# A change to a kernel

A Trainium2 kernel in Tile. Each change is traced through the code before it is run; then its result is given, and at the end why.

## The inputs

From the reference program:

~~~python
D_MODEL = 1024
BATCH = 1
SEQ = 512
DEPTH = 1
HEAD_DIM = 64
SSD_HEADS = 16
SSD_GROUPS = 2
SSD_STATE = 128
SSD_CONV = 4
SSD_CHUNK = 128
SSD_WIDTH = SSD_HEADS * HEAD_DIM
SSD_BC_WIDTH = SSD_GROUPS * SSD_STATE
SSD_XBC_WIDTH = SSD_WIDTH + 2 * SSD_BC_WIDTH
FOX_HEADS = 16
FOX_WIDTH = FOX_HEADS * HEAD_DIM
Q_BLOCK = 128
MIX_WIDTH = SSD_WIDTH + FOX_WIDTH
D_FF = 2816
FFN_CONV = 3
NORM_EPS = 1e-6
Z_END = SSD_WIDTH
XBC_END = Z_END + SSD_XBC_WIDTH
DT_END = XBC_END + SSD_HEADS
Q_END = DT_END + FOX_WIDTH
K_END = Q_END + FOX_WIDTH
V_END = K_END + FOX_WIDTH
IN_COLS = V_END + FOX_HEADS
PLE_DIM = 256
EPS = 1e-6
RET_HEADS = 4
RET_DK = 128
RET_DV = 128
RET_CHUNK = 128
SWA_HEADS = 8
SWA_KV_HEADS = 2
SWA_GROUP = SWA_HEADS // SWA_KV_HEADS
SWA_HD = 64
WINDOW = 128
N_GROUPS = 4
EXPERTS_PER_GROUP = 8
N_EXPERTS = N_GROUPS * EXPERTS_PER_GROUP
EXPERT_FF = 256
TOP_K = 2
RET_QK = RET_HEADS * RET_DK
RET_V = RET_HEADS * RET_DV
SWA_Q = SWA_HEADS * SWA_HD
def setup_inputs(seed=0):
    out = dict(first_inputs(seed))
    for name, value in second_inputs(seed + 1).items():
        if name != "x":
            out[name + "_2"] = value
    return out
def setup_inputs(seed=0):
    import zlib
    import numpy as np
    out = dict(_drawn_inputs(seed))
    spreads = {}
    factors = {'fox_q_norm_w': 6.348,
     'fox_k_norm_w': 5.681,
     'ffn_conv_b': 2.714,
     'mix_norm_g_2': 3.065,
     'ret_gn_g_2': 5.331,
     'ret_gn_b_2': 5.211,
     'q_norm_g_2': 8.0,
     'k_norm_g_2': 6.74,
     'attn_sinks_2': 115.165,
     'ffn_norm_g_2': 2.806,
     'b_router_group_2': 18.085,
     'b_router_expert_2': 6.475,
     'ple_gate_norm_g_2': 38.424,
     'ple_norm_g_2': 125.081}
    for name, (base, spread) in spreads.items():
        noise = np.random.default_rng([zlib.crc32(name.encode()), seed]).standard_normal(out[name].shape)
        drawn = base * np.exp(spread * noise) if base else spread * noise
        out[name] = jnp.asarray(drawn.astype(out[name].dtype))
    for name, factor in factors.items():
        out[name] = (out[name] * factor).astype(out[name].dtype)
    return out
~~~

## The kernel

This version passes the check below. Parts that the changes do not touch are left out, as marked.

~~~python
import math
from contextlib import ExitStack, contextmanager, nullcontext
import numpy as np
import concourse.bass as bass
import concourse.tile as tile
from concourse import mybir
F32 = mybir.dt.float32
F32R = mybir.dt.float32r
BF16 = mybir.dt.bfloat16
I32 = mybir.dt.int32
AF = mybir.ActivationFunctionType
OP = mybir.AluOpType
AX = mybir.AxisListType
PSUM = bass.MemoryType.PSUM
DRAM = bass.MemoryType.DRAM
T = 512
NT = 4
D = 1024
KB = 8
EPS = 1e-6
# ... lines 21 to 23 left out
DFF = 2816
FF_TILES = 22
FF_HALF = 11
RQ0, RK0, RV0, RG0, SQ0, SK0, SV0, GR0, GS0 = 0, 512, 1024, 1536, 2048, 2560, 2688, 2816, 3840
N_EXP = 32
SLOTS = 64
RING = (2, 3)
# ... lines 31 to 37 stand in the diff
    k, f = w.shape
    return np.ascontiguousarray(w.reshape(k // 128, 128, f // 128, 128).transpose(2, 1, 0, 3).reshape(f // 128, 128, k))
def _tiles_b(w, n=256):
    k, f = w.shape
    return np.ascontiguousarray(w.reshape(k // 128, 128, f // n, n).transpose(2, 1, 0, 3).reshape(f // n, 128, k // 128 * n))
def _constants():
    c = {}
# ... lines 45 to 49 left out
    lg = np.log1p(-np.exp2(-5.0 - np.arange(4)))
    diff = i[None, :] - i[:, None]
    dm = np.where(diff[None] >= 0, np.exp(np.maximum(diff, 0)[None] * lg[:, None, None]), 0.0) * 128 ** -0.5
    c["retmask"] = dm.transpose(1, 0, 2).reshape(128, 512)
    c["retzeta"] = (np.exp((127 - i)[:, None] * lg[None]) * 128 ** -0.5)
    c["retxi"] = np.tile(np.exp((i + 1)[None, :] * lg[:, None]).reshape(1, 512), (128, 1))
# ... lines 56 to 61 left out
    c["eidx"] = np.tile(np.arange(32)[None, :], (128, 1))
# ... lines 63 to 75 left out
def _prepare(inp):
# ... lines 77 to 95 left out
    a["wout2"] = _tiles_b(g["w_out_2"][0])
    gap = np.zeros((D, 4), np.float32)
    a["wr"] = _tiles_b(np.concatenate([g["w_router_group_2"][0], gap, g["w_router_expert_2"][0]], axis=1), 40)[0]
# ... lines 99 to 117 left out
    rows = [
# ... lines 119 to 137 left out
class Chip:
    def __init__(self, tc, ctx, a, dbg=None):
        self.tc, self.nc, self.ctx, self.a = tc, tc.nc, ctx, a
        self.dbg = dbg or (lambda *_: None)
        self.n = 0
        self.const = ctx.enter_context(tc.tile_pool(name="const", bufs=1))
        self.base = ctx.enter_context(tc.tile_pool(name="ring", bufs=1))
        self.use_rings()
        self.engines = "sv"
        self.small = ctx.enter_context(tc.tile_pool(name="small", bufs=2))
        self.psum = ctx.enter_context(tc.tile_pool(name="psum", bufs=1, space=PSUM))
        self.dram = ctx.enter_context(tc.tile_pool(name="dram", bufs=1, space=DRAM))
    def name(self, s):
        self.n += 1
        return f"{s}_{self.n}"
    def acc(self):
        return self.psum.tile([128, 512], F32, name=self.name("acc"), tag="acc", bufs=4)
    def aux(self):
        return self.psum.tile([128, 512], F32, name=self.name("aux"), tag="aux", bufs=4)
    def sm(self, shape, dt=F32, tag=None, bufs=None, pool=None):
        return (pool or self.small).tile(shape, dt, name=self.name(tag), tag=tag, bufs=bufs)
    def split(self, hi, lo, src, engines="sv"):
        nc = self.nc
        if engines[0] == "s":
            nc.scalar.activation(hi, src, AF.Copy)
        else:
            nc.vector.tensor_copy(hi, src)
        (nc.vector if engines[1] == "v" else nc.gpsimd).tensor_tensor(lo, src, hi.bitcast(F32), op=OP.subtract)
    def weights(self, src, engines=None):
        cols = src.shape[-1]
        return self.split_weights(self.fetch(src), engines, cols)
    def fetch(self, src, queue=None):
        raw = self.raw()
        (queue or self.nc.sync).dma_start(raw[:, :src.shape[-1]], src)
        return raw
    def split_weights(self, raw, engines=None, cols=1024):
# ... lines 174 to 176 left out
    def split_tiles(self):
        ring, n = next(self.pairs)
        return tuple(ring.tile([128, 1024], F32R, name=self.name("w" + k), tag="w" + k, bufs=n) for k in "hl")
    def raw(self):
        ring, n = next(self.raws)
        return ring.tile([128, 1024], F32, name=self.name("wr"), tag="wr", bufs=n)
# ... lines 183 to 186 left out
        p = p or self.tc.alloc_tile_pool(name=self.name("ring"), bufs=1)
        self.use_rings(*beside, (p, nr, n))
        return p
    def less_ring(self, p, beside=()):
        self.use_rings(*beside)
        p.release()
    def mm3(self, out, a, b, start, stop):
        mm = self.nc.tensor.matmul
        mm(out, a[0], b[0], start=start, stop=False)
        mm(out, a[0], b[1], start=False, stop=False)
        mm(out, a[1], b[0], start=False, stop=stop)
    def proj_a(self, xt, src, eat):
        k = src.shape[-1] // 128
        ps = self.acc()
        w = self.weights(src)
        for kb in range(k):
# ... lines 203 to 205 left out
    def proj_halves(self, xt, srcs, eat):
        ws = [self.weights(src) for src in srcs]
        ps = [self.acc() for _ in srcs]
# ... lines 209 to 217 left out
    def proj_b(self, xt, src, eat, n=256):
        k = src.shape[-1] // n
        per = 1024 // n
        ws = []
        for k0 in range(0, k, per):
            ws.append(self.weights(src[:, k0 * n:min(k, k0 + per) * n]))
        self.proj_b_loaded(xt, lambda kb: (ws[kb // per], (kb % per) * n), k, eat, n)
    def proj_bt(self, xt, srcs, eat, n=256, raws=()):
# ... lines 226 to 228 left out
        ws = [[self.split_weights(raws.pop(0), "sg") if raws else self.weights(src[:, k0 * n:min(k, k0 + per) * n])
               for k0 in range(0, k, per)] for src in srcs]
        for tp in range(NT // 2):
            ps = [self.acc().rearrange("p (a b) -> p a b", a=2) for _ in srcs]
            for ti in range(2):
                t = 2 * tp + ti
                xb = _block(xt, t)
                for i in range(len(srcs)):
                    for kb in range(k):
                        w, o = ws[i][kb // per], (kb % per) * n
                        self.mm3(ps[i][:, ti], (xb[0][:, kb], xb[1][:, kb]),
                                 (w[0][:, o:o + n], w[1][:, o:o + n]), kb == 0, kb == k - 1)
                    eat(t, i, ps[i][:, ti])
    def proj_b_loaded(self, xt, wsel, k, eat, n=256):
        for tp in range(NT // 2):
            ps = self.acc().rearrange("p (a b) -> p a b", a=2)
            for ti in range(2):
                t = slice((2 * tp + ti) * 128, (2 * tp + ti) * 128 + 128)
                for kb in range(k):
                    w, o = wsel(kb)
# ... lines 249 to 259 stand in the diff
        v.tensor_scalar(y.bitcast(I32), t.bitcast(I32), -1.0, float(0x5F3759DF), op0=OP.mult, op1=OP.add)
        for k in (1.0, -2.0, 16.0):
            if sh == [128, 1]:
                v.scalar_tensor_tensor(t, y, y, ms, op0=OP.mult, op1=OP.mult)
            else:
                v.tensor_tensor(t, y, y, op=OP.mult)
                v.tensor_tensor(t, t, ms, op=OP.mult)
            v.scalar_tensor_tensor(y, t, -3.0 * k * k, y, op0=OP.add, op1=OP.mult)
        v.tensor_scalar(y, y, -1.0 / 8192, None, op0=OP.mult)
        return y
    def row(self, key, pool, tag="row", t=None):
        o, n = ROWS_OFF[key]
        if t is None:
            t = pool.tile([128, n], F32, name=self.name(key), tag=tag, bufs=1)
        self.nc.sync.dma_start(t, self.a["rows"][:, o:o + n].to_broadcast([128, n]))
        return t
    def transpose(self, out, src, rows=128):
        self.nc.tensor.transpose(out, src, self.ident[:rows, :rows])
    def normalize(self, xt_, wrow, out, scratch, n=D):
        nc = self.nc
        ss = self.sm([128, 1], tag="nss")
        nc.scalar.activation(scratch, xt_, AF.Square, accum_out=ss)
# ... lines 282 to 300 left out
    def columns(self):
# ... lines 302 to 304 left out
        self.rows = self.const.tile([128, 108], F32, name="rows")
# ... lines 306 to 313 left out
    return [pool.tile([128, k, T], F32R, name=c.name(tag + s), tag=tag + s, bufs=1) for s in "hl"]
def first_mixer(c, xt, zraws):
    tc, nc, a = c.tc, c.nc, c.a
    v, s, pe = nc.vector, nc.scalar, nc.tensor
    xpool = c.tc.alloc_tile_pool(name="x", bufs=1, side="right")
# ... lines 319 to 329 left out
    ps = c.acc()
    for kb in range(KB):
# ... lines 332 to 335 left out
    ps = c.aux()
# ... lines 337 to 345 left out
    s.activation(u, u, AF.Exp, scale=-1.0)
# ... lines 347 to 364 left out
    ps = c.aux()
# ... lines 366 to 370 left out
        ps = c.aux()
# ... lines 372 to 381 left out
    with tc.tile_pool(name="ssd", bufs=1) as p:
# ... lines 383 to 459 left out
                xd = p.tile([128, 8, 64], F32, name=c.name("xd"), tag="xd", bufs=2)
# ... lines 461 to 484 left out
    c.engines = "sv"
    with tc.tile_pool(name="fox", bufs=1) as p:
# ... lines 487 to 584 left out
    c.engines = "sv"
# ... lines 586 to 588 left out
def add_product(c, x, xt, src, done=None):
    for n in range(2):
        c.proj_b(xt, src(n), residual(c, x, n))
    def eat(t, i, ps):
        o = x[t][:, 512 + i * 256:768 + i * 256]
        c.nc.vector.tensor_tensor(o, ps, o, op=OP.add)
        if i and done:
            done(t)
    c.proj_bt(xt, [src(2), src(3)], eat)
def residual(c, x, n):
    def eat(tp, ps):
        for ti in range(2):
            o = x[2 * tp + ti][:, n * 256:n * 256 + 256]
            c.nc.vector.tensor_tensor(o, ps[:, ti], o, op=OP.add)
    return eat
def resplit(c, xt, src, kbs):
    for kb in kbs:
        c.split(xt[0][:, kb, :], xt[1][:, kb, :], src[:, kb, :])
class Norm:
    def __init__(self, c, x, xt, w, work, tag="xn", bufs=3):
        self.c, self.x, self.xt, self.w = c, x, xt, w
        self.scratch = lambda: c.sm([128, D], tag=tag, bufs=bufs, pool=work)
    def block(self, t):
        xn = self.scratch()
        self.c.normalize(self.x[t], self.w, xn, xn)
        self.c.to_xt(xn, _block(self.xt, t))
def ffn(c, x, xt, follow):
    tc, nc, a = c.tc, c.nc, c.a
    v, s = nc.vector, nc.scalar
    extra = c.more_ring(*EXTRA)
    ring = (extra, *EXTRA)
    more = c.more_ring(0, FFN_SPLIT, beside=[ring])
    with tc.tile_pool(name="ffn", bufs=1) as p:
# ... lines 622 to 652 left out
def second_mixer(c, x, xt, xtp, xpool, extra):
    tc, nc, a = c.tc, c.nc, c.a
    v, s, pe = nc.vector, nc.scalar, nc.tensor
    p0 = tc.alloc_tile_pool(name="mix2", bufs=1)
    xd = c.dram.tile([NT, 128, D], F32, name="xd")
# ... lines 658 to 667 left out
    with tc.tile_pool(name="ret", bufs=1) as p:
# ... lines 669 to 744 left out
    p1 = tc.alloc_tile_pool(name="mix2b", bufs=1)
# ... lines 746 to 748 left out
    with tc.tile_pool(name="swa", bufs=1) as p:
# ... lines 750 to 770 left out
        for src, ss, n, tg in ((kk, kss, 8, "kr"), (q, qss, 32, "qr2")):
# ... lines 772 to 779 left out
        pk = c.aux()
# ... lines 781 to 803 left out
        def values(t, g, pb, nb):
# ... lines 805 to 814 left out
            tmp = p.tile([64, 4, 128], F32, name=c.name("sot"), tag="sot", bufs=1)
# ... lines 816 to 820 left out
        for t in range(NT):
# ... lines 822 to 824 left out
            for g in range(2):
                pb = p.tile([128, 4, 256], F32, name=c.name("spb"), tag="spb", bufs=2)
                nm = c.sm([128, 4], tag="snm")
                den = c.sm([128, 4], tag="sden")
                es = c.sm([128, 4], tag="ses")
                nss = []
                for hh in range(4):
# ... lines 832 to 836 left out
                    v.tensor_tensor_reduce(ns[:, :nk], sc[:, :nk], sbias[:, h * 256 + 256 - nk:h * 256 + 256],
                                           scale=-1.0, scalar=nsink[:, h:h + 1], op0=OP.add, op1=OP.min,
                                           accum_out=nm[:, hh:hh + 1])
                    s.activation(pb[:, hh, :nk], ns[:, :nk], AF.Exp, scale=-1.0, bias=nm[:, hh:hh + 1],
                                 accum_out=den[:, hh:hh + 1])
# ... lines 842 to 858 left out
    with tc.tile_pool(name="merge", bufs=1) as p:
# ... lines 860 to 863 left out
        xr2, xs2 = ([p.tile([128, 4, T], F32R, name=n + k) for k in "hl"] for n in ("xr2", "xs2"))
# ... lines 865 to 875 left out
        for i in range(KB // 2):
            w = c.weights(a["w_swa_o_2"][i])
            for j in range(2):
# ... lines 879 to 881 left out
                ps = c.acc()
                for kb in range(4):
                    o = slice(j * 512 + kb * 128, j * 512 + kb * 128 + 128)
                    c.mm3(ps, (w[0][:, o], w[1][:, o]), (xs2[0][:, kb, :], xs2[1][:, kb, :]), kb == 0, kb == 3)
                v.tensor_tensor(gs[f], gs[f], ps, op=OP.mult)
                v.tensor_tensor(gsum[:, f], gsum[:, f], gs[f], op=OP.add)
        xt = _xt_tiles(c, xtp, "xt")
        resplit(c, xt, gsum, range(KB))
    gp.release()
    p1.release()
    p0.release()
    c.less_ring(extra)
    xpool = tc.alloc_tile_pool(name="x2", bufs=1, side="right")
    x = residual_tiles(c, xpool)
# ... lines 896 to 902 stand in the diff
        self.c, self.rings, self.n = c, [], 0
    def add(self, pool, tag, n):
        self.rings += [(pool, tag, n)] * n
    def tile(self, dt=F32):
        pool, tag, n = self.rings[self.n % len(self.rings)]
        self.n += 1
        return pool.tile([128, 1024], dt, name=self.c.name("wc"), tag=tag, bufs=n)
    def fetch(self, src, queue=None):
        w = self.tile()
# ... lines 912 to 923 stand in the diff
        c, p, r = self.c, self.p, 64 * self.n
        ps = c.acc()
        for kb in range(KB):
            for i in range(self.n):
                c.nc.tensor.matmul(ps[self.half(i)], xg(kb, i), self.wu[kb // 2][i][:, kb % 2 * 512:kb % 2 * 512 + 512],
                                   start=kb == 0, stop=kb == KB - 1)
        self.hid = p.tile([r, 256], F32, name=c.name("hid"), tag="hid", bufs=2)
        c.nc.scalar.activation(self.hid, ps[:r, 0:256], AF.Silu)
        c.nc.vector.tensor_tensor(self.hid, self.hid, ps[:r, 256:512], op=OP.mult)
    def turn(self):
        c, p, r = self.c, self.p, 64 * self.n
        pt = c.aux()
        for j in range(2):
            c.transpose(pt[:, j * r:j * r + r], self.hid[:, j * 128:j * 128 + 128], r)
        self.hT = p.tile([128, 2, r], F32, name=c.name("hT"), tag="hT", bufs=2)
        c.nc.vector.tensor_copy(self.hT, pt[:, :2 * r].rearrange("p (j n) -> p j n", j=2))
    def down(self):
        c, r = self.c, 64 * self.n
        ps = [c.acc() for _ in range(2)]
        for j in range(2):
            for n in range(2):
                for i in range(self.n):
                    c.nc.tensor.matmul(ps[n][self.half(i)], self.hT[:, j, self.half(i)],
                                       self.wd[j][i][:, n * 512:n * 512 + 512], start=j == 0, stop=j == 1)
        c.nc.scalar.activation(self.rows[:, :512], ps[0][:r], AF.Copy)
        c.nc.vector.tensor_copy(self.rows[:, 512:], ps[1][:r])
        return self.rows
def overflow(c, x, routing, slot, wt, extra, pled, out):
# ... lines 952 to 956 left out
    some = nc.values_load(extra[0:1, 1:2], min_val=0, max_val=1, skip_runtime_bounds_check_because="0 or 1")
    wgu, wdn = a["wgu"].rearrange("e p c -> (e p) c"), a["wdn"].rearrange("e p c -> (e p) c")
    with tc.For_i(0, some, 1):
        ring = c.more_ring(2, 5)
# ... lines 961 to 963 left out
        hf = [_hf_tile(c, routing.p, t) for t in range(NT)]
        w = c.row("n_ffn2", p)
        for t in range(NT):
            xi = c.sm([128, D], tag="x3", bufs=1, pool=p)
            nc.sync.dma_start(xi, routing.xd[t])
            xn = c.sm([128, D], tag="x3n", bufs=1, pool=p)
# ... lines 970 to 972 left out
        xt = BlockTiles(c, routing.p)
        ple = p.tile([128, NT, D], F32, name="ople")
        r = []
        for t in range(NT):
            nc.sync.dma_start(ple[:, t], pled[t])
            xn = c.sm([128, D], tag="x3n", bufs=1, pool=p)
            ss = c.sm([128, 1], tag="nss")
# ... lines 980 to 992 left out
def more_rounds(c, p, ring, x, hf, rel, wt, iota, wgu, wdn, rounds):
    tc, nc = c.tc, c.nc
    v, s, pe = nc.vector, nc.scalar, nc.tensor
    chunks = Chunks(c)
    chunks.add(ring, "wr", 2)
    chunks.add(ring, "wh", 5)
    with tc.For_i(0, rounds * N_EXP * SLOTS, N_EXP * SLOTS) as r:
        with tc.For_i(0, N_EXP, 1) as e:
            ohe = p.tile([128, NT, SLOTS], F32R, name="ohe")
            ohw = p.tile([SLOTS, NT, 128], F32, name="ohw")
            for t in range(NT):
                o = p.tile([128, 2, SLOTS], F32, name="ohe0")
                for k in range(2):
                    v.tensor_scalar(o[:, k], iota[:, :SLOTS], rel[:, k, t:t + 1], None, op0=OP.is_equal)
                v.tensor_tensor(ohe[:, t], o[:, 0], o[:, 1], op=OP.add)
                for k in range(2):
                    v.tensor_scalar(o[:, k], o[:, k], wt[:, k, t:t + 1], None, op0=OP.mult)
                v.tensor_tensor(o[:, 0], o[:, 0], o[:, 1], op=OP.add)
                ps = c.aux()
                c.transpose(ps[:SLOTS, :128], o[:, 0])
                s.copy(ohw[:, t], ps[:SLOTS, :128])
            v.tensor_scalar(rel, rel, float(SLOTS), None, op0=OP.subtract)
            xg = p.tile([128, KB, SLOTS], F32, name="xge")
            for kb in range(KB):
                ps = c.aux()
                for t in range(NT):
                    for k in range(2):
                        pe.matmul(ps[:, :SLOTS], hf[t][:, k, kb * 128:kb * 128 + 128], ohe[:, t],
# ... lines 1021 to 1027 stand in the diff
            for t in range(NT):
                for n in range(2):
                    ps = c.acc()
                    ns = slice(n * 512, n * 512 + 512)
                    pe.matmul(ps, ohw[:, t], y[:, ns], start=True, stop=True)
                    v.tensor_tensor(x[t][:, ns], x[t][:, ns], ps, op=OP.add)
def _hf_tile(c, p, t):
    return p.tile([128, 2, D], F32R, name=c.name("hf"), tag=f"hf{t}", bufs=1)
class BlockTiles:
    def __init__(self, c, p):
        self.make = lambda t: _hf_tile(c, p, t).rearrange("p x (k n) -> p x k n", k=KB)
        self.tiles = {}
# ... lines 1040 to 1043 left out
class Routing:
    def __init__(self, c, x):
        tc, nc, a = c.tc, c.nc, c.a
        v = nc.vector
        self.c, self.x = c, x
        self.p = p = tc.alloc_tile_pool(name="moe", bufs=1, side="right")
        self.ring = tc.alloc_tile_pool(name="ring2", bufs=1, side="right")
        self.rp = rp = tc.alloc_tile_pool(name="route", bufs=1, side="right")
        o0 = CONST_OFF["iota64"][0]
        self.cst = p.tile([128, 288], F32, name="cst3")
        nc.sync.dma_start(self.cst, a["const"][:, o0:o0 + 288])
        self.hf = [_hf_tile(c, p, t) for t in range(NT)]
        self.wr = rp.tile([128, KB, 40], F32, name="wr")
        nc.sync.dma_start(self.wr, a["wr"].rearrange("p (k e) -> p k e", k=KB))
        v.tensor_tensor(self.wr, self.wr, c.col("n_ffn2", 0, KB)[:, :, None].to_broadcast([128, KB, 40]), op=OP.mult)
        self.rb = rp.tile([128, 40], F32, name="rb40")
        v.memset(self.rb[:, 4:8], NEG)
# ... lines 1061 to 1067 stand in the diff
        self.onesb = p.tile([128, 128], BF16, name="onesb")
        v.memset(self.onesb, 1.0)
        self.m = [self.sm([NT, 5], f"m{k}") for k in range(2)]
        self.o = [self.sm([NT, 5, 8], f"o{k}") for k in range(2)]
        self.oh = self.sm([2, NT, 4, 8], "oh")
        self.both = self.sm([NT, 32], "rboth", BF16)
# ... lines 1074 to 1118 stand in the diff
            v.tensor_reduce(m, vals, axis=AX.X, op=OP.max)
            v.tensor_tensor(o, vals, m[:, :, :, None].to_broadcast([128, n, 5, 8]), op=OP.is_ge)
            i = sm([5, 8], "ti")
            flat = lambda x: x.rearrange("p t g e -> p (t g) e")
            v.scalar_tensor_tensor(flat(i), eidx[:, None, :8].to_broadcast([128, 5 * n, 8]), 64.0, flat(o),
                                   op0=OP.subtract, op1=OP.mult)
            im = sm([5], "tm")
            v.tensor_reduce(im, i, axis=AX.X, op=OP.min)
            v.tensor_tensor(o, i, im[:, :, :, None].to_broadcast([128, n, 5, 8]), op=OP.is_equal)
            return o
        o = [top(0, self.lg[:, tt])]
        rest = sm([5, 8], "rest")
        v.scalar_tensor_tensor(rest, o[0], -3e38, self.lg[:, tt], op0=OP.mult, op1=OP.add)
        o.append(top(1, rest))
        group = o[0][:, :, 0, 0:4, None].to_broadcast([128, n, 4, 8])
        for k in range(2):
# ... lines 1135 to 1156 stand in the diff
    p, rp, hf, slot, both = routing.p, routing.rp, routing.hf, routing.slot, routing.both
    iota = routing.cst[:, :256]
    xtp.release()
    op = tc.alloc_tile_pool(name="onehot", bufs=1)
    def onehot_tile():
        return op.tile([128, NT, 256], F32R, name=c.name("ohq"), tag="ohq", bufs=1)
    def onehot(oq, t, s4):
        o = op.tile([128, 256], F32, name=c.name("oht"), tag="oht", bufs=1)
        v.tensor_scalar(o, iota, s4[:, 0, t:t + 1], None, op0=OP.is_equal)
        return v.scalar_tensor_tensor(oq[:, t], iota, s4[:, 1, t:t + 1], o, op0=OP.is_equal, op1=OP.add)
    def gather(ps, oq, kbs, ts, whole=()):
        for j, kb in enumerate(kbs):
            ks = slice(kb * 128, kb * 128 + 128)
            for t in ts:
                start, stop = t == 0 and j == 0, t == NT - 1 and j == 1
                if t in whole:
                    pe.matmul(ps[:, j], routing.xn[t][:, ks], oq[:, t].bitcast(F32), start=start, stop=stop)
                    continue
                for k in range(2):
                    pe.matmul(ps[:, j], hf[t][:, k, ks], oq[:, t], start=start and k == 0, stop=stop and k == 1)
    def part(ps):
        return ps.rearrange("p (j n) -> p j n", j=2)
    oq = onehot_tile()
    parts = []
    for t in range(NT):
        onehot(oq, t, slot)
    whole = range(SPLIT, NT)
    for t in range(NT):
        for kb in range(0, KB, 2):
# ... lines 1186 to 1236 stand in the diff
    for k, n in zip("rhl", (RING[0], RING[1], RING[1])):
        chunks.add(c.base, "w" + k, n)
    def slots4(q):
# ... lines 1240 to 1263 stand in the diff
        for t in range(NT):
            o = [p.tile([128, 128], F32, name=c.name("ohw"), tag=tag, bufs=1) for tag in ("ohw", "ohw2")]
            for k in range(2):
                v.tensor_scalar(o[k], iota[:, 128:], s4[:, k, t:t + 1], wt[:, k, t:t + 1], op0=OP.is_equal, op1=OP.mult)
            v.tensor_tensor(o[0], o[0], o[1], op=OP.add)
            ps = c.aux()
            c.transpose(ps[:, :128], o[0])
            v.tensor_scalar(oT[:, t * 128:t * 128 + 128], ps[:, :128], 0.0, None, op0=OP.is_gt)
            v.tensor_reduce(sums[:, t:t + 1], ps[:, :128], axis=AX.X, op=OP.add)
        v.tensor_reduce(w, sums, axis=AX.X, op=OP.add)
    def tail():
        y = last.rows
        xt = BlockTiles(c, moe)
        junk = op.tile([128, D], F32, name="junk", tag="ohq", bufs=1)
        raws, w, pairs, r = [], [], {}, {}
        def fetch(i):
            raws.append(chunks.fetch(a["wpleg"][i // 4][:, i % 4 * 1024:i % 4 * 1024 + 1024], nc.sync if i < 4 else nc.scalar))
        def split(i):
            w.append(gate_weights(c, raws[i], i, [chunks.tile(F32R) for _ in "hl"]))
# ... lines 1283 to 1300 left out
        def end(t):
            for n, ps in enumerate(pairs[t]):
                ns = slice(n * 512, n * 512 + 512)
                v.tensor_tensor(x[t][:, ns], x[t][:, ns], ps, op=OP.add)
        def turn(t):
            c.to_xt(x[t], xt(t))
        def squares(ts):
            ss = c.sm([128, len(ts)], tag="gss")
            for i, t in enumerate(ts):
                s.activation(junk, x[t], AF.Square, accum_out=ss[:, i:i + 1])
            rs = c.rsqrt(ss, 1.0 / D, "gr")
            r.update({t: rs[:, i:i + 1] for i, t in enumerate(ts)})
        def logits(t, n, between=lambda: None):
            ps = c.aux() if n else c.acc()
            gate(c, ps, xt(t), w[4 * n:4 * n + 4], between)
# ... lines 1316 to 1323 stand in the diff
        last.turn()
        split(0)
        last.down()
        for n in range(2):
            half(n)
        pair(0)
        gathered(0, 0, False)
        split(1)
# ... lines 1332 to 1334 left out
        split(2)
        gathered(2, 0, True)
        pair(1)
        turn(0)
        split(3)
# ... lines 1340 to 1347 left out
        ps = {0: logits(0, 0, lambda: turn(1))}
# ... lines 1349 to 1351 left out
        ps[1] = logits(1, 0, lambda: turn(2))
        pair(3)
        end(3)
        split(5)
        ps[2] = logits(2, 0, lambda: turn(3))
        split(6)
        split(7)
# ... lines 1359 to 1362 left out
        ps[3] = logits(3, 0)
        for t in range(2, NT):
            eat(ps[t], t, 0)
        for t in range(NT - 1):
            eat(logits(t, 1), t, 512)
        for o in (0, 256):
# ... lines 1369 to 1383 stand in the diff
            if e == 28:
                late, yh, yl = (chunks.tile(F32R) for _ in range(3))
                ws = p.tile([128, 1], F32, name="wslot")
                turned(late[:, :T], ws)
            if e < COMBINED:
                last.turn()
                if q < 7:
                    dispatch(*nxt, 2 * e4 + 2)
                nc.scalar.dma_start(ydram[e * SLOTS:(e + 2) * SLOTS], last.down())
            if e4 == 2:
                cur = nxt
            if e + 2 == COMBINED:
                yg = [_hf_tile(c, moe, t).bitcast(F32) for t in range(NT)]
                for t in range(NT):
                    for k in range(2):
                        nc.gpsimd.indirect_dma_start(out=yg[t][:, k], out_offset=None, in_=ydram[:, :],
# ... lines 1400 to 1408 stand in the diff
def ple_values(c, p):
    nc, a = c.nc, c.a
    v, s = nc.vector, nc.scalar
    pled = c.dram.tile([NT, 128, D], F32, name="pled")
    w = c.row("n_ple", p)
    hi, lo = (w.rearrange("p (k t) -> p k t", k=2) for w in c.weights(a["pT"]))
    ws = [c.weights(a["wple"][kb]) for kb in range(2)]
    for t in range(NT):
        tb = slice(t * 128, t * 128 + 128)
        o = p.tile([128, D], F32, name=c.name("ple"), tag="ple", bufs=2)
        sq = c.sm([128, 2], tag="pss")
        ss = c.sm([128, 1], tag="pss1")
        for n in range(2):
            ns = slice(n * 512, n * 512 + 512)
            ps = c.acc()
            for kb in range(2):
                c.mm3(ps, (hi[:, kb, tb], lo[:, kb, tb]), (ws[kb][0][:, ns], ws[kb][1][:, ns]), kb == 0, kb == 1)
            s.activation(o[:, ns], ps, AF.Copy)
            s.activation(ps, ps, AF.Square, accum_out=sq[:, n:n + 1])
        v.tensor_reduce(ss, sq, axis=AX.X, op=OP.add)
        r = c.rsqrt(ss, 1.0 / D, "pr")
        nc.gpsimd.tensor_tensor(o, o, w, op=OP.mult)
        s.activation(o, o, AF.Copy, scale=r)
        nc.gpsimd.dma_start(pled[t], o)
    return pled
def gate_weights(c, raw, i, hl=None):
# ... lines 1435 to 1440 left out
def gate(c, ps, xb, w, between=lambda: None, o=0, n=512):
    for kb in range(KB):
# ... lines 1443 to 1446 left out
def gated(c, g, ps, r, x, ple, out, eng=None):
    nc = c.nc
    nc.scalar.activation(g, ps, AF.Sigmoid, scale=r)
# ... lines 1450 to 1452 left out
def emit(tc, a, out, dbg=None, stop=None):
    with ExitStack() as ctx:
# ... lines 1455 to 1457 left out
        x0 = tc.alloc_tile_pool(name="x0", bufs=1, side="right")
# ... lines 1459 to 1467 left out
        xtp = tc.alloc_tile_pool(name="xt", bufs=1)
        xt = _xt_tiles(c, xtp, "xt")
        for t in range(NT):
            xn = c.sm([128, D], tag="xn", bufs=2, pool=x0)
# ... lines 1472 to 1475 left out
        xt = _xt_tiles(c, xtp, "xt")
# ... lines 1477 to 1484 left out
        work = tc.alloc_tile_pool(name="norm", bufs=1, side="right")
        extra = c.more_ring(*EXTRA)
        xf = tc.alloc_tile_pool(name="xf", bufs=1)
        xt = _xt_tiles(c, xf, "xf")
        resplit(c, xt, mixf, range(KB))
        norm = Norm(c, x, _xt_tiles(c, xtp, "xt"), c.row("n_ffn", work), work)
# ... lines 1491 to 1496 left out
        xt, extra = ffn(c, x, norm.xt, lambda: Norm(c, x, _xt_tiles(c, xtp, "xt"), c.row("n_mix2", work), work))
# ... lines 1498 to 1500 left out
        xpool, x, routing, pled = second_mixer(c, x, xt, xtp, xpool, extra)
# ... lines 1502 to 1517 left out
~~~

## The check

Each version is built for the chip and then run in the instruction-level simulator with its race detector on. The run must end, and the outputs must be finite and agree with the reference within bounds. A version can fail by a data race, a semaphore race, a deadlock, NaN or inf, wrong values, a read of memory that it has not written, or a refusal by the build. The simulator fills memory that was never written with NaN and refuses most reads of bytes that still belong to an earlier tile. Tile gives a tile its slot at its first write; tiles of one tag take their slots in the order in which the code first writes them, while other ready work may be reordered; a deadlock over slots is found when the kernel is built.

## Change 1, to the kernel above

~~~diff
--- before.py
+++ after.py
@@ -31,7 +31,8 @@
 EXTRA = (2, 2)
 FFN_SPLIT = 1
 RING2 = 15
-RING3 = 5
+RING3 = 3
+RING4 = 2
 SPLIT = 2
 COMBINED = 30
 def _tiles_a(w):
@@ -249,11 +250,16 @@
                     self.mm3(ps[:, ti, :n], (xt[0][:, kb, t], xt[1][:, kb, t]),
                              (w[0][:, o:o + n], w[1][:, o:o + n]), kb == 0, kb == k - 1)
             eat(tp, ps)
-    def rsqrt(self, ss, scale, tag="rs", pool=None):
+    def rsqrt(self, ss, scale, tag="rs", pool=None, more=None):
         v = self.nc.vector
         sh = list(ss.shape)
         ms = self.sm(sh, F32, tag + "m", pool=pool)
-        v.tensor_scalar(ms, ss, scale, EPS, op0=OP.mult, op1=OP.add)
+        if more is None:
+            v.tensor_scalar(ms, ss, scale, EPS, op0=OP.mult, op1=OP.add)
+        else:
+            m0 = self.sm(sh, F32, tag + "0", pool=pool)
+            v.tensor_scalar(m0, more, scale, EPS, op0=OP.mult, op1=OP.add)
+            v.scalar_tensor_tensor(ms, ss, scale, m0, op0=OP.mult, op1=OP.add)
         y = self.sm(sh, F32, tag + "y", pool=pool)
         t = self.sm(sh, F32, tag + "t", pool=pool)
         v.tensor_scalar(t.bitcast(I32), ms.bitcast(I32), 1, None, op0=OP.logical_shift_right)
@@ -896,7 +902,9 @@
     for t in range(NT):
         nc.sync.dma_start(x[t], xd[t])
     routing = Routing(c, x)
-    add_product(c, x, xt, lambda n: a["wout2"][n], routing.block)
+    for n in range(2):
+        c.proj_b(xt, a["wout2"][n], residual(c, x, n))
+    routing.last(xt, [a["wout2"][n] for n in (2, 3)])
     return xpool, x, routing, pled
 class Chunks:
     def __init__(self, c):
@@ -912,12 +920,12 @@
         (queue or self.c.nc.sync).dma_start(w, src)
         return w
 class Pair:
-    def __init__(self, c, p, chunks, wgu, wdn):
+    def __init__(self, c, p, rows, chunks, wgu, wdn):
         self.c, self.p, self.n = c, p, len(wgu)
         fetch = lambda ws, i: [chunks.fetch(w[:, i * 1024:i * 1024 + 1024]) for w in ws]
         self.wu = [fetch(wgu, i) for i in range(4)]
         self.wd = [fetch(wdn, i) for i in range(2)]
-        self.rows = p.tile([64 * self.n, D], F32, name=c.name("ye"), tag="ye", bufs=2)
+        self.rows = rows.tile([64 * self.n, D], F32, name=c.name("ye"), tag="ye", bufs=2)
     def half(self, i):
         return slice(64 * i, 64 * i + 64)
     def up(self, xg):
@@ -1021,7 +1029,7 @@
                                   start=t == 0 and k == 0, stop=t == NT - 1 and k == 1)
                 s.copy(xg[:, kb], ps[:, :SLOTS])
             rows = bass.ds(e * 128, 128)
-            ex = Pair(c, p, chunks, [wgu[rows]], [wdn[rows]])
+            ex = Pair(c, p, p, chunks, [wgu[rows]], [wdn[rows]])
             ex.up(lambda kb, i: xg[:, kb])
             ex.turn()
             y = ex.down()
@@ -1061,7 +1069,7 @@
         v.tensor_copy(self.rb[:, 0:4], c.srow("rb")[:, 0:4])
         v.tensor_copy(self.rb[:, 8:], c.srow("rb")[:, 4:])
         self.lg = self.sm([NT, 5, 8], "lg")
-        self.pl, self.rs, self.xn, self.ss = {}, {}, {}, self.sm([NT], "rss")
+        self.pl, self.rs, self.xn, self.ee, self.ss = {}, {}, {}, {}, self.sm([2, NT], "rss")
         self.xd = c.dram.tile([NT, 128, D], F32, name="x3d")
         self.strib = p.tile([128, 128], BF16, name="strib")
         v.tensor_tensor(self.strib, c.tri, c.ident, op=OP.subtract)
@@ -1074,45 +1082,95 @@
         self.slot = c.small.tile([128, 2, NT], F32, name="slot", bufs=1)
     def sm(self, shape, tag, dt=F32):
         return self.rp.tile([128] + shape, dt, name=self.c.name(tag), tag=tag)
-    def block(self, t):
-        c, x, rp = self.c, self.x[t], self.rp
-        nc, s = c.nc, c.nc.scalar
-        hT = rp.tile([128, KB, 128], F32, name=c.name("hT"), tag="hT", bufs=2)
-        s.activation(self.hf[t][:, 0], x, AF.Square, accum_out=self.ss[:, t:t + 1])
-        for q in range(0, KB, 4):
+    def last(self, xt, srcs):
+        c, x = self.c, self.x
+        pe, v, s = c.nc.tensor, c.nc.vector, c.nc.scalar
+        ws = [[self.split_chunk(c, src[:, k * 1024:k * 1024 + 1024], src is srcs[-1] and k) for k in range(2)] for src in srcs]
+        hT, acc = {}, {}
+        def turn(t, q):
+            if t not in hT:
+                hT[t] = self.rp.tile([128, KB, 128], F32, name=c.name("hT"), tag="hT", bufs=2)
             ps = c.aux()
             for j in range(4):
-                c.transpose(ps[:, j * 128:j * 128 + 128], x[:, (q + j) * 128:(q + j + 1) * 128])
-            (c.nc.vector.tensor_copy if t == NT - 1 and q else s.copy)(hT[:, q:q + 4], ps.rearrange("p (j t) -> p j t", j=4))
-        self.pl[t] = c.aux()[:, :40]
-        for kb in range(KB):
-            nc.tensor.matmul(self.pl[t], hT[:, kb], self.wr[:, kb], start=kb == 0, stop=kb == KB - 1)
-        if t:
-            self.route(range(2) if t == 1 else range(t, t + 1))
-        s.dma_start(self.xd[t], x)
-    def route(self, ts):
-        c, v, s = self.c, self.c.nc.vector, self.c.nc.scalar
-        tt = slice(ts[0], ts[-1] + 1)
-        rs = c.rsqrt(self.ss[:, tt], 1.0 / D, f"rr{ts[0]}", self.rp)
-        for i, t in enumerate(ts):
-            v.scalar_tensor_tensor(self.lg[:, t].rearrange("p g e -> p (g e)"), self.pl[t], rs[:, i:i + 1], self.rb,
-                                   op0=OP.mult, op1=OP.add)
+                c.transpose(ps[:, j * 128:j * 128 + 128], x[t][:, (q + j) * 128:(q + j + 1) * 128])
+            s.copy(hT[t][:, q:q + 4], ps.rearrange("p (j t) -> p j t", j=4))
+        def square(t, h):
+            s.activation(self.hf[t][:, h, :512], x[t][:, h * 512:h * 512 + 512], AF.Square, accum_out=self.ss[:, h, t:t + 1])
+        def logits(t, kbs=range(KB)):
+            if kbs[0] == 0:
+                self.pl[t] = c.aux()[:, :40]
+            for kb in kbs:
+                pe.matmul(self.pl[t], hT[t][:, kb], self.wr[:, kb], start=kb == 0, stop=kb == KB - 1)
+        def product(t, i, kbs=range(KB)):
+            if t % 2 == 0 and kbs[0] == 0:
+                acc[i] = c.acc().rearrange("p (a b) -> p a b", a=2)
+            for kb in kbs:
+                w, o = ws[i][kb // 4], kb % 4 * 256
+                c.mm3(acc[i][:, t % 2], tuple(h[:, kb, t * 128:t * 128 + 128] for h in xt),
+                      (w[0][:, o:o + 256], w[1][:, o:o + 256]), kb == 0, kb == KB - 1)
+            if kbs[-1] == KB - 1:
+                o = x[t][:, 512 + i * 256:768 + i * 256]
+                self.added = v.tensor_tensor(o, acc[i][:, t % 2], o, op=OP.add)
+        first, rest = range(4), range(4, KB)
+        with self.c.tc.manual_schedule(engines={mybir.EngineType.PE, mybir.EngineType.Activation}):
+            product(0, 0)
+            turn(0, 0)
+            square(0, 0)
+            product(0, 1)
+            turn(1, 0)
+            square(1, 0)
+            product(1, 0)
+            turn(0, 4)
+            square(0, 1)
+            product(1, 1)
+            logits(0)
+            turn(2, 0)
+            square(2, 0)
+            product(2, 0)
+            turn(1, 4)
+            square(1, 1)
+            product(2, 1, first)
+            logits(1)
+            self.choose((0, 1))
+            turn(3, 0)
+            square(3, 0)
+            product(2, 1, rest)
+            self.scale(0)
+            self.scale(1)
+            product(3, 0)
+            turn(2, 4)
+            square(2, 1)
+            product(3, 1, first)
+            logits(2)
+            self.choose((2,))
+            self.scale(2)
+            logits(3, first)
+            product(3, 1, rest)
+            self.rank((0, 1))
+            square(3, 1)
+            turn(3, 4)
+            logits(3, rest)
+            self.choose((3,))
+            self.scale(3)
+            self.rank((2,))
+            self.rank((3,))
+        for t in range(NT):
+            s.dma_start(self.xd[t], x[t])
+    def split_chunk(self, c, src, beside):
+        if not beside:
+            return c.weights(src)
+        h, l = (self.ring.tile([128, 1024], F32R, name=c.name("wc"), tag="wc", bufs=RING2) for _ in "hl")
+        c.split(h, l, c.fetch(src))
+        return h, l
+    def choose(self, ts):
+        c, v = self.c, self.c.nc.vector
+        n, tt = len(ts), slice(ts[0], ts[-1] + 1)
+        rs = c.rsqrt(self.ss[:, 1, tt], 1.0 / D, f"rr{ts[0]}", self.rp, self.ss[:, 0, tt])
         for i, t in enumerate(ts):
             self.rs[t] = rs[:, i:i + 1]
-            if t < SPLIT:
-                self.halve(t)
-            else:
-                self.xn[t] = self.rp.tile([128, D], F32, name=c.name("xn"), tag="xn", bufs=NT - SPLIT)
-                s.activation(self.xn[t], self.x[t], AF.Copy, scale=self.rs[t])
-        self.slots(ts)
-    def halve(self, t):
-        x, h, rs = self.x[t], self.hf[t], self.rs[t]
-        self.c.nc.scalar.activation(h[:, 0], x, AF.Copy, scale=rs)
-        self.c.nc.vector.scalar_tensor_tensor(h[:, 1], x, rs, h[:, 0].bitcast(F32), op0=OP.mult, op1=OP.subtract)
-    def slots(self, ts):
-        c, n, tt = self.c, len(ts), slice(ts[0], ts[-1] + 1)
+            v.scalar_tensor_tensor(self.lg[:, t].rearrange("p g e -> p (g e)"), self.pl[t], self.rs[t], self.rb,
+                                   op0=OP.mult, op1=OP.add)
         sm, oh = lambda shape, tag, dt=F32: self.sm([n] + shape, f"{tag}{n}", dt), self.oh[:, :, tt]
-        v, pe = c.nc.vector, c.nc.tensor
         eidx = self.cst[:, 256:288]
         def top(k, vals):
             m, o = self.m[k][:, tt], self.o[k][:, tt]
@@ -1135,22 +1193,36 @@
             v.tensor_tensor(oh[:, k], group, o[k][:, :, 1:], op=OP.mult)
         oh = oh.rearrange("p k t g e -> p k t (g e)")
         v.tensor_tensor(self.both[:, tt], oh[:, 0], oh[:, 1], op=OP.add)
+        tmp, self.ee[ts[0]] = self.sm([2, n, 32], f"rtmp0{n}"), self.sm([2, n], f"ree{ts[0]}")
+        v.tensor_tensor(tmp, oh, eidx[:, None, None, :].to_broadcast([128, 2, n, 32]), op=OP.mult)
+        v.tensor_reduce(self.ee[ts[0]], tmp, axis=AX.X, op=OP.add)
+    def rank(self, ts):
+        c, n, tt = self.c, len(ts), slice(ts[0], ts[-1] + 1)
+        v, pe = c.nc.vector, c.nc.tensor
         ps = c.aux()[:, :n * 32].rearrange("p (t e) -> p t e", t=n)
         for i, t in enumerate(ts):
             for t2 in range(t):
                 pe.matmul(ps[:, i], self.onesb, self.both[:, t2], start=t2 == 0, stop=False)
             pe.matmul(ps[:, i], self.strib, self.both[:, t], start=t == 0, stop=True)
-        tmp = [self.sm([2, n, 32], f"rtmp{k}{n}") for k in range(2)]
-        ee, rk, ri = (self.sm([2, n], f"{k}{n}", dt) for k, dt in (("ree", F32), ("rrk", F32), ("rri", I32)))
-        v.tensor_tensor(tmp[0], oh, eidx[:, None, None, :].to_broadcast([128, 2, n, 32]), op=OP.mult)
-        v.tensor_reduce(ee, tmp[0], axis=AX.X, op=OP.add)
-        v.tensor_tensor(tmp[1], ps[:, None].to_broadcast([128, 2, n, 32]), oh, op=OP.mult)
-        v.tensor_reduce(rk, tmp[1], axis=AX.X, op=OP.add)
+        tmp, oh = self.sm([2, n, 32], f"rtmp1{n}"), self.oh[:, :, tt].rearrange("p k t g e -> p k t (g e)")
+        rk, ri = (self.sm([2, n], f"{k}{n}", dt) for k, dt in (("rrk", F32), ("rri", I32)))
+        v.tensor_tensor(tmp, ps[:, None].to_broadcast([128, 2, n, 32]), oh, op=OP.mult)
+        v.tensor_reduce(rk, tmp, axis=AX.X, op=OP.add)
         v.tensor_copy(ri, rk)
         slot = self.slot[:, :, tt]
-        v.scalar_tensor_tensor(slot, ee, float(SLOTS), rk, op0=OP.mult, op1=OP.add)
+        v.scalar_tensor_tensor(slot, self.ee[ts[0]], float(SLOTS), rk, op0=OP.mult, op1=OP.add)
         v.tensor_scalar(ri, ri, 6, None, op0=OP.logical_shift_right)
         v.scalar_tensor_tensor(slot, ri, float((N_EXP - 1) * SLOTS), slot, op0=OP.mult, op1=OP.add)
+    def scale(self, t):
+        if t < SPLIT:
+            self.halve(t)
+        else:
+            self.xn[t] = self.rp.tile([128, D], F32, name=self.c.name("xn"), tag="xn", bufs=NT - SPLIT)
+            self.c.nc.scalar.activation(self.xn[t], self.x[t], AF.Copy, scale=self.rs[t])
+    def halve(self, t):
+        x, h, rs = self.x[t], self.hf[t], self.rs[t]
+        self.c.nc.scalar.activation(h[:, 0], x, AF.Copy, scale=rs)
+        self.c.nc.vector.scalar_tensor_tensor(h[:, 1], x, rs, h[:, 0].bitcast(F32), op0=OP.mult, op1=OP.subtract)
 def experts(c, x, routing, xtp, pled, out):
     tc, nc, a = c.tc, c.nc, c.a
     v, s, pe = nc.vector, nc.scalar, nc.tensor
@@ -1186,51 +1258,8 @@
             if t == 0:
                 parts.append(part(c.acc()))
             gather(parts[kb // 2], oq, (kb, kb + 1), (t,), whole)
-    for t in whole:
-        routing.halve(t)
-    sm, (m1, m2) = routing.sm, routing.m
-    pr5 = sm([NT, 5, 8], "pr5")
-    v.tensor_tensor(pr5, routing.lg, m1[:, :, :, None].to_broadcast([128, NT, 5, 8]), op=OP.subtract)
-    s.activation(pr5, pr5, AF.Exp)
-    p1, p2 = sm([NT, 5], "p1"), sm([NT, 5], "p2")
-    v.tensor_reduce(p1, pr5, axis=AX.X, op=OP.add)
-    v.reciprocal(p1, p1)
-    v.tensor_tensor(p2, m2, m1, op=OP.subtract)
-    s.activation(p2, p2, AF.Exp)
-    v.tensor_tensor(p2, p2, p1, op=OP.mult)
-    sel, pk = sm([2, NT, 4], "sel"), sm([2, NT], "pk")
-    for k, m in enumerate((p1, p2)):
-        v.tensor_tensor(sel[:, k], m[:, :, 1:], routing.o[0][:, :, 0, 0:4], op=OP.mult)
-    v.tensor_reduce(pk, sel, axis=AX.X, op=OP.add)
-    den = sm([NT], "rden")
-    v.tensor_tensor(den, pk[:, 0], pk[:, 1], op=OP.add)
-    v.reciprocal(den, den)
-    v.tensor_tensor(den, den, p1[:, :, 0], op=OP.mult)
-    wt = c.small.tile([128, 2, NT], F32, name="wt", bufs=1)
-    sloti = c.small.tile([128, 2, NT], I32, name="sloti", bufs=1)
-    v.tensor_tensor(wt, pk, den[:, None, :].to_broadcast([128, 2, NT]), op=OP.mult)
-    pc = c.aux()
-    for t in range(NT):
-        pe.matmul(pc[:, :32], routing.onesb, both[:, t], start=t == 0, stop=t == NT - 1)
-    cmax = sm([1], "rcmax")
-    v.tensor_reduce(cmax, pc[:, :32], axis=AX.X, op=OP.max)
-    v.tensor_scalar(cmax, cmax, float(SLOTS - 1), None, op0=OP.add)
-    extra = p.tile([128, 2], I32, name="extra")
-    v.tensor_copy(extra[:, 0:1], cmax)
-    v.tensor_scalar(extra[:, 0:1], extra[:, 0:1], 6, None, op0=OP.logical_shift_right)
-    v.tensor_scalar(extra[:, 0:1], extra[:, 0:1], -1, None, op0=OP.add)
-    v.tensor_scalar(extra[:, 1:2], extra[:, 0:1], 1, None, op0=OP.min)
-    rp.release()
-    c.dbg("slot", slot)
-    c.dbg("wt", wt)
-    rows = COMBINED * SLOTS
-    ydram = c.dram.tile([rows, D], F32, name="ydram")
-    first = c.small.tile([128, 2, NT], F32, name="first", bufs=1)
-    v.tensor_scalar(first, slot, float(rows), None, op0=OP.is_lt)
-    v.tensor_tensor(first, first, wt, op=OP.mult)
-    v.tensor_scalar(sloti, slot, float(rows - 1), None, op0=OP.min)
     ring3 = tc.alloc_tile_pool(name="ring3", bufs=1)
-    moe, p = p, tc.alloc_tile_pool(name="exp", bufs=1)
+    moe, p0 = p, tc.alloc_tile_pool(name="exp0", bufs=1)
     chunks = Chunks(c)
     chunks.add(routing.ring, "wc", RING2)
     chunks.add(ring3, "wc", RING3)
@@ -1240,24 +1269,25 @@
         s4 = c.sm([128, 2, NT], tag="s4")
         v.tensor_scalar(s4, slot, float(256 * q), None, op0=OP.subtract)
         return s4
-    def xg_tile():
-        return p.tile([128, KB, 4, 64], F32, name=c.name("xg"), tag="xg", bufs=2)
+    def xg_tile(q):
+        return (p if q % 2 else p0).tile([128, KB, 4, 64], F32, name=c.name("xg"), tag="xg", bufs=1)
     def onehots(q):
         s4 = slots4(q)
         oq = onehot_tile()
         for t in range(NT):
             onehot(oq, t, s4)
-        return oq, xg_tile()
+        return oq, q
     def dispatch(oq, xg, kb, ps=None):
         if ps is None:
             ps = part(c.aux())
             gather(ps, oq, (kb, kb + 1), range(NT))
         for j in range(2):
             xk, pk, g = xg[:, kb + j], ps[:, j].rearrange("p (e n) -> p e n", e=4), c.col("n_ffn2", kb + j)
-            if j:
+            if kb % 4:
                 s.activation(xk, pk, AF.Copy, scale=g)
             else:
-                v.tensor_scalar(xk, pk, g, None, op0=OP.mult)
+                r = v.tensor_scalar(xk, pk, g, None, op0=OP.mult)
+        return r if kb % 4 == 0 else None
     def turned(oT, w):
         s4 = slots4(7)
         sums = p.tile([128, NT], F32, name="wsum")
@@ -1316,8 +1346,8 @@
             return ps
         def eat(ps, t, o, n=512, eng=None):
             ns = slice(o, o + n)
-            tag = "ye" if t % 2 else "xg"
-            g = p.tile([128, n], F32, name=c.name("g"), tag=tag, bufs=2)
+            pool, tag, bufs = (p, "ye", 2) if t % 2 else (p if t else p0, "xg", 1)
+            g = pool.tile([128, n], F32, name=c.name("g"), tag=tag, bufs=bufs)
             gated(c, g, ps, r[t], x[t][:, ns], ple[t][:, ns], out[t * 128:t * 128 + 128, ns], eng)
         for i in range(4):
             fetch(i)
@@ -1369,15 +1399,65 @@
             pl = c.acc()[:, :256]
             gate(c, pl, xt(NT - 1), w[4:], o=o, n=256)
             eat(pl, NT - 1, 512 + o, 256, v)
-    cur = oq, xg_tile()
+    cur, taken = (oq, xg_tile(0)), None
     for kb in range(0, KB, 2):
-        dispatch(*cur, kb, parts[kb // 2])
+        taken = dispatch(*cur, kb, parts[kb // 2]) or taken
+    later = ExitStack()
+    later.enter_context(tc.issue_after(taken.ins))
+    for t in whole:
+        routing.halve(t)
+    sm, (m1, m2) = routing.sm, routing.m
+    pr5 = sm([NT, 5, 8], "pr5")
+    v.tensor_tensor(pr5, routing.lg, m1[:, :, :, None].to_broadcast([128, NT, 5, 8]), op=OP.subtract)
+    s.activation(pr5, pr5, AF.Exp)
+    p1, p2 = sm([NT, 5], "p1"), sm([NT, 5], "p2")
+    v.tensor_reduce(p1, pr5, axis=AX.X, op=OP.add)
+    v.reciprocal(p1, p1)
+    v.tensor_tensor(p2, m2, m1, op=OP.subtract)
+    s.activation(p2, p2, AF.Exp)
+    v.tensor_tensor(p2, p2, p1, op=OP.mult)
+    sel, pk = sm([2, NT, 4], "sel"), sm([2, NT], "pk")
+    for k, m in enumerate((p1, p2)):
+        v.tensor_tensor(sel[:, k], m[:, :, 1:], routing.o[0][:, :, 0, 0:4], op=OP.mult)
+    v.tensor_reduce(pk, sel, axis=AX.X, op=OP.add)
+    den = sm([NT], "rden")
+    v.tensor_tensor(den, pk[:, 0], pk[:, 1], op=OP.add)
+    v.reciprocal(den, den)
+    v.tensor_tensor(den, den, p1[:, :, 0], op=OP.mult)
+    wt = c.small.tile([128, 2, NT], F32, name="wt", bufs=1)
+    sloti = c.small.tile([128, 2, NT], I32, name="sloti", bufs=1)
+    v.tensor_tensor(wt, pk, den[:, None, :].to_broadcast([128, 2, NT]), op=OP.mult)
+    pc = c.aux()
+    for t in range(NT):
+        pe.matmul(pc[:, :32], routing.onesb, both[:, t], start=t == 0, stop=t == NT - 1)
+    cmax = sm([1], "rcmax")
+    v.tensor_reduce(cmax, pc[:, :32], axis=AX.X, op=OP.max)
+    v.tensor_scalar(cmax, cmax, float(SLOTS - 1), None, op0=OP.add)
+    extra = p.tile([128, 2], I32, name="extra")
+    v.tensor_copy(extra[:, 0:1], cmax)
+    v.tensor_scalar(extra[:, 0:1], extra[:, 0:1], 6, None, op0=OP.logical_shift_right)
+    v.tensor_scalar(extra[:, 0:1], extra[:, 0:1], -1, None, op0=OP.add)
+    v.tensor_scalar(extra[:, 1:2], extra[:, 0:1], 1, None, op0=OP.min)
+    c.dbg("slot", slot)
+    c.dbg("wt", wt)
+    rows = COMBINED * SLOTS
+    ydram = c.dram.tile([rows, D], F32, name="ydram")
+    first = c.small.tile([128, 2, NT], F32, name="first", bufs=1)
+    v.tensor_scalar(first, slot, float(rows), None, op0=OP.is_lt)
+    v.tensor_tensor(first, first, wt, op=OP.mult)
+    v.tensor_scalar(sloti, slot, float(rows - 1), None, op0=OP.min)
+    nxt = onehots(1)
+    later.close()
+    rp.release()
+    p = tc.alloc_tile_pool(name="exp", bufs=1)
+    ring4 = tc.alloc_tile_pool(name="ring4", bufs=1)
+    chunks.add(ring4, "wc", RING4)
     with tc.manual_schedule(engines={mybir.EngineType.PE}):
         for e in range(0, N_EXP, 2):
             q, e4 = divmod(e, 4)
             if e4 == 0 and q < 7:
-                nxt = onehots(q + 1)
-            last = Pair(c, p, chunks, [a["wgu"][e + i] for i in range(2)], [a["wdn"][e + i] for i in range(2)])
+                nxt = (nxt if q == 0 else onehots(q + 1))[0], xg_tile(q + 1)
+            last = Pair(c, p0, p, chunks, [a["wgu"][e + i] for i in range(2)], [a["wdn"][e + i] for i in range(2)])
             last.up(lambda kb, i: cur[1][:, kb, e4 + i])
             if q < 7:
                 dispatch(*nxt, 2 * e4)
@@ -1400,9 +1480,8 @@
                                                      in_offset=bass.IndirectOffsetOnAxis(ap=sloti[:, k, t:t + 1], axis=0))
     with tc.manual_schedule(engines={mybir.EngineType.PE, mybir.EngineType.Activation, mybir.EngineType.DVE, mybir.EngineType.Pool}):
         tail()
-    p.release()
-    ring3.release()
-    op.release()
+    for pool in (ring4, p, p0, ring3, op):
+        pool.release()
     routing.ring.release()
     overflow(c, x, routing, slot, wt, extra, pled, out)
     moe.release()
~~~

### Trace

1. Hunks in order.
- Constants: `RING3` 5→3, new `RING4 = 2`.
- `rsqrt`: optional `more`, new tile `tag + "0"`.
- `second_mixer`: `add_product` becomes two `proj_b` calls and `routing.last`.
- `Pair`: `rows` ("ye") comes from a pool of its own. `more_rounds` passes `p` twice.
- `Routing.__init__`: `ss` becomes [128, 2, NT], `ee` is new.
- `block/route/slots` become `last/choose/rank/scale`, with PE and Activation under `manual_schedule`. This touches "acc", "aux", "hT" (bufs 2), "wh/wl", "wc".
- `experts`: the routing-weight block moves below the first dispatch. Pool "exp0" is new. "exp" and "ring4" are allocated after `rp.release()`.
- "xg" has bufs 1, alternating `p0` and `p`. The `dispatch` engine is chosen by `kb % 4`. The `eat` pools and the release order change.

2. Weights in `last`. `c.less_ring(extra)` leaves the base rings, `RING = (2, 3)`, so three split pairs. Four chunks are live together. `src is srcs[-1] and k` is false for three chunks, and 1 for the fourth, which takes two "wc" tiles from `self.ring` at `bufs=RING2`. `Chunks.tile` asks the same pool for tag "wc" with n = RING2 and shape [128, 1024], which matches. Three chunks fit three slots. The body of `use_rings` is left out.

3. Product arithmetic. `ws[i][kb // 4]` at `kb % 4 * 256` covers 2048 columns = 8 kb × 256. `acc[i]` is made at t = 0 and t = 2, four tiles on bufs 4. Can `start=True` for t = 1 spoil t = 0 in the same bank? The Trainium skill, PSUM page, says the first matmul clears the bits of the whole bank but not the data. The t = 0 group is complete by then. Between `product(2, 1, first)` and `rest`, the only matmuls are `logits(1)` and `turn(3, 0)`, both on "aux" banks. Between the halves of `product(3, 1)` stand `logits(2)` and `logits(3, first)`, also aux. No open group loses its bits.

4. Reads of x. `turn(t, 0)` and `square(t, 0)` read columns 0:512, finished by the two `proj_b` calls. `turn(t, 4)` and `square(t, 1)` read 512:1024. t=0 follows `product(0, 1)`, t=1 follows `product(1, 1)`, t=2 follows `product(2, 1, rest)`, t=3 follows `product(3, 1, rest)`. Each `product(t, 0)` comes earlier. `scale(t)` and the `xd` store therefore see the final rows.

5. The "aux" ring, 4 slots, in first-write order: 1 turn(0,0), 2 turn(1,0), 3 turn(0,4), 4 pl0, 5 turn(2,0), 6 turn(1,4), 7 pl1, 8 turn(3,0), 9 turn(2,4), 10 pl2, 11 pl3, 12 rank(0,1), 13 turn(3,4), 14 rank(2), 15 rank(3). Does an allocation wait on a reader traced after it? Under strict rotation, tile 8 needs pl0 read, which `choose((0, 1))` does just before. Tile 11 needs pl1, read in the same call. 12 and 13 need the copies of 8 and 9. 14 needs pl2, read in `choose((2,))`. 15 needs pl3, read in `choose((3,))`. Every release precedes its reuse.

6. "hT", bufs 2. `hT[2]` is first written in `turn(2, 0)`, after `logits(0)` on PE. `hT[3]` is written in `turn(3, 0)`, after `logits(1)`. `logits(3, first)` reads kb 0..3 from `turn(3, 0)`. `logits(3, rest)` reads kb 4..7 after `turn(3, 4)`. pl3 keeps its own bank while tiles 12 and 13 start elsewhere, so its group accumulates correctly.

7. `ss` and `choose`. `choose((0, 1))` reads `ss[:, 0:2, 0:2]`, written by the four squares for t = 0, 1 above it. `choose((2,))` follows `square(2, 1)`, and `choose((3,))` follows `square(3, 1)`. `ms = ss1*scale + (ss0*scale + EPS)` counts EPS once. For n = 1 the shape is [128, 1]. The junk squares land in `hf[t][:, h, :512]`, and `halve(t)` overwrites both halves fully: t = 0, 1 in `scale`, t = 2, 3 before `onehots(1)` is gathered.

8. Tags in `rank`. `ee` now outlives `choose`, and its tags are ree0, ree2, ree3, distinct, so `choose((3,))` does not wait on `rank((2,))`. The n = 1 scratch tags (ti1, tm1, rest1, rtmp01, rtmp11, rrk1, rri1) are finished within each call. `rank((3,))` reads `both[:, 0:4]`, all written by `choose`. The groups in `rank((0, 1))` run one after the other in a bank.

9. The name `p` in `experts`. `extra = p.tile(...)` now runs while `p` is still the moe pool, since rebinding comes after `rp.release()`. `extra` thus survives into `overflow`. `xg_tile(0)` uses `p0`. `xg_tile(1)` is first called at e = 0, after rebinding. `turned` and `eat` run later still.

10. "ohq", bufs 1. `onehots(1)` waits for the gathers into `parts`, which read `routing.xn` for t = 2, 3 and `hf` for t = 0, 1. `taken` is the DVE result of kb = 4: kb = 0 gives r, kb = 2 None, kb = 4 r, kb = 6 None. The `issue_after` edges point at an instruction traced earlier, and `taken` depends on nothing in the block, so no cycle forms. `pc` on PE has no reader ahead of it. `rp.release()` follows the last `sm` tile and all readers of `xn`, `lg`, `m`, `o`.

11. "xg" alternation. xg(0) in p0 is read by `up` at e = 0, 2. xg(1) in p is written at those trips. xg(2) in p0 is first written at e = 4 by `dispatch(*nxt, 0)`, after `up` at e = 2. xg(7) in p is written at e = 24, 26, after xg(5) is read at e = 20, 22, and read at e = 28, 30. The dispatched kb are 0, 2 then 4, 6, all eight. In `eat`, t = 0 takes p0 "xg", last used by xg(6) at e = 26. t = 2 takes p "xg", free after `up` at e = 30. Tiles of [128, 512] fit both tags.

12. Chunk ring. The count is 15 + 3 + (2 + 3 + 3) + 2 = 28, against 15 + 5 + 8 = 28 before. The period is unchanged, and each sub-ring is visited n times per period. Only the order differs. The two "wc" tiles of step 2 are released after `product(3, 1, rest)`. Pair e = 0 takes positions 0..11 and e = 2 takes 12..23, so ring4 at 26, 27 is first met at e = 4.

13. Space. Before `rp.release()`, ring3 (12 KiB) and exp0 ("xg" 8 KiB, "hid" 2 KiB, "hT" 2 KiB) now coexist with `rp`: 24 KiB. `xtp.release()` has freed two 16 KiB tiles, of which "onehot" takes 5 KiB. That leaves 27 KiB for 24 KiB. After the release the sum matches the old one: 20 KiB of ring, 16 KiB of "xg". Placement across pools depends on lines left out, so the full total cannot be formed. The left-side releases ring4, p, p0, ring3, op reverse the allocation order.

14. Weighing. No fault is found in the printed lines. The riskiest new access is pl3, open across two other aux allocations. It is closed by `self.choose((3,))` standing before `self.rank((3,))`, and by `logits(3, rest)` following `turn(3, 4)`. The remaining risks are a refusal for space or pool placement, then a slot deadlock in the left-out tail order. The forecast is a pass.

Verdict before the run: it passes the check (chance of passing: 77 in 100).

### Result

The version passed the check. It also gave the right result on a Trainium2 chip.

## Why change 1 passed

A near version deadlocked:

~~~text
DeadlockException: Deadlock detected!
Tile wh_1856_12345 (needed by I-12347, InstActivation from kernel.py::163) is waiting for a slot of tag 'wh' of pool 'ring' (bufs=3); all of that tag's slots are held by wh_1847_12327, wh_1850_12333, wh_1853_12339.
Tile wc_1978_13093 (needed by I-13094, InstDMACopy from kernel.py::920) is waiting for a slot of tag 'wr' of pool 'ring' (bufs=2); all of that tag's slots are held by wc_1977_13091, wr_1855_12343.
[cut]
~~~

From that version to this one:

~~~diff
--- before.py
+++ after.py
@@ -1086,5 +1086,5 @@
         c, x = self.c, self.x
         pe, v, s = c.nc.tensor, c.nc.vector, c.nc.scalar
-        ws = [[c.weights(src[:, k * 1024:k * 1024 + 1024]) for k in range(2)] for src in srcs]
+        ws = [[self.split_chunk(c, src[:, k * 1024:k * 1024 + 1024], src is srcs[-1] and k) for k in range(2)] for src in srcs]
         hT, acc = {}, {}
         def turn(t, q):
@@ -1157,4 +1157,10 @@
         for t in range(NT):
             s.dma_start(self.xd[t], x[t])
+    def split_chunk(self, c, src, beside):
+        if not beside:
+            return c.weights(src)
+        h, l = (self.ring.tile([128, 1024], F32R, name=c.name("wc"), tag="wc", bufs=RING2) for _ in "hl")
+        c.split(h, l, c.fetch(src))
+        return h, l
     def choose(self, ts):
         c, v = self.c, self.c.nc.vector
~~~

`last` keeps four split weight chunks live, two for each of `srcs`, and every token block reads all four. The message gives tag 'wh' of pool 'ring' only `bufs=3`.

In the near version all four chunks came from `c.weights`. The first 'wh' slot frees only after kb 0..3 of `product(3, 0)`. `manual_schedule` fixes PE order, so that call stands behind `product(0, 1)`, whose kb 4..7 read `ws[1][1]`, the fourth chunk. That is likely wh_1856_12345, needed by I-12347, the copy in `split`, while wh_1847_12327, wh_1850_12333 and wh_1853_12339 hold the three slots. The 'wr' wait is likely a consequence: wr_1855_12343 stays held until that split runs. Tile found the cycle while building, so no program existed.

The passing version breaks the cycle with `src is srcs[-1] and k`. It is true for the fourth chunk alone, and `split_chunk` then takes `h, l` from `self.ring`, tag "wc", `bufs=RING2`. Three chunks meet three slots.

The rule comes from the code and the message: under a fixed engine order, tiles of one tag that are live together must not outnumber its slots. The earlier `proj_bt` call also loaded four chunks. It had no `manual_schedule`, so matmuls on `src(2)` could likely run ahead and free a slot.

The trace in hindsight. Step 2 decided the case: four chunks live, three in the base ring, the fourth in "wc". It rested on the left-out `use_rings`; the message confirms `bufs=3` for 'wh' and `bufs=2` for 'wr'. It did not state why a fourth 'wh' tile hangs, namely `product(0, 1)` fixed before `product(3, 0)`. Step 14 ranked `pl3` as riskiest, while the near version broke on the weight slots. The counts hold on recount: 15 "aux" tiles, 28 chunks, 24 KiB against 27 KiB. Step 13 left pool placement to unprinted lines and step 14 left the tail order open; the pass settles both, with no refusal for space and no slot deadlock."}

To carry over. When a loop that reuses weight tiles across all token blocks moves under `manual_schedule`, count the tiles of each tag that are live together against its `bufs`. Check that the last reader freeing a slot does not stand behind an instruction that needs the next tile of that tag.
